# A change to a kernel

A Trainium2 kernel in Tile. Each change is traced through the code before it is run; then its result is given, and at the end why.

## The inputs

From the reference program:

~~~python
D_MODEL = 1024
BATCH = 1
SEQ = 256
DEPTH = 1
NSA_HEADS = 8
NSA_KV_GROUPS = 2
NSA_HEAD_DIM = 64
NSA_WIDTH = NSA_HEADS * NSA_HEAD_DIM
NSA_KV_WIDTH = NSA_KV_GROUPS * NSA_HEAD_DIM
CMP_LEN = 32
CMP_STRIDE = 16
CMP_HIDDEN = 256
SEL_BLOCK = 64
SEL_TOPN = 16
WINDOW = 512
Q_BLOCK = 128
ROPE_THETA = 500000.0
ROPE_DIM = NSA_HEAD_DIM // 4
RET_HEADS = 4
RET_QK_DIM = 128
RET_V_DIM = 256
RET_QK_WIDTH = RET_HEADS * RET_QK_DIM
RET_V_WIDTH = RET_HEADS * RET_V_DIM
RET_CHUNK = 128
RET_ROPE_BASE = 10000.0
RMS_EPS = 1e-6
GN_EPS = 1e-6
PROJ_SIZES = (
    NSA_WIDTH,
    NSA_KV_WIDTH,
    NSA_KV_WIDTH,
    NSA_KV_WIDTH,
    NSA_KV_WIDTH,
    NSA_KV_WIDTH,
    NSA_KV_WIDTH,
    NSA_HEADS * 3,
    NSA_WIDTH,
    RET_QK_WIDTH,
    RET_QK_WIDTH,
    RET_V_WIDTH,
    RET_V_WIDTH,
    D_MODEL,
    D_MODEL,
)
PROJ_TOTAL = sum(PROJ_SIZES)
N_MEM = 256
SSD_EXPAND = 2
D_INNER = SSD_EXPAND * D_MODEL
SSD_HEAD_DIM = 64
SSD_HEADS = D_INNER // SSD_HEAD_DIM
def setup_inputs(seed=0):
    out = dict(first_inputs(seed))
    for name, value in second_inputs(seed + 1).items():
        if name != "x":
            out[name + "_2"] = value
    return out
def setup_inputs(seed=0):
    import zlib
    import numpy as np
    out = dict(_drawn_inputs(seed))
    spreads = {}
    factors = {'b_nsa_gate': 3.271,
     'cmp_pe_k': 8.0,
     'cmp_pe_v': 6.053,
     'norm_mix_2': 2.699,
     'conv_b_2': 3.283,
     'ssd_norm_2': 3.26,
     'q_a_norm_2': 8.0,
     'kv_a_norm_2': 6.017,
     'norm_xattn_2': 8.0,
     'norm_mem_2': 8.0,
     'b_router_group_2': 29.56,
     'b_router_expert_2': 34.92,
     'norm_final_2': 7.885,
     'd_skip_2': 3.025,
     'norm_moe_2': 8.0}
    for name, (base, spread) in spreads.items():
        noise = np.random.default_rng([zlib.crc32(name.encode()), seed]).standard_normal(out[name].shape)
        drawn = base * np.exp(spread * noise) if base else spread * noise
        out[name] = jnp.asarray(drawn.astype(out[name].dtype))
    for name, factor in factors.items():
        out[name] = (out[name] * factor).astype(out[name].dtype)
    return out
~~~

## The kernel

This version passes the check below. Parts that the changes do not touch are left out, as marked.

~~~python
import math
from contextlib import ExitStack
import numpy as np
import concourse.bacc as bacc
import concourse.bass as bass
import concourse.tile as tile
from concourse import mybir
from concourse.bass_utils import run_bass_kernel_spmd
F32 = mybir.dt.float32
F32R = mybir.dt.float32r
I32 = mybir.dt.int32
AF = mybir.ActivationFunctionType
OP = mybir.AluOpType
AX = mybir.AxisListType
PSUM = bass.MemoryType.PSUM
# ... lines 16 to 21 stand in the diff
        self.at, self.parts, self.n = {}, [], 0
    def add(self, name, a):
        a = np.asarray(a)
        a = a.reshape(a.shape[0], -1)
        self.at[name] = (self.n, a.shape[1])
        self.n += a.shape[1]
        self.parts.append(a)
    def array(self):
        return np.ascontiguousarray(np.concatenate(self.parts, axis=1))
def constants():
    c = Packer()
    f = np.float32
    i = np.arange(P)
    c.add("tri", (i[:, None] <= i[None, :]).astype(f))
# ... lines 36 to 38 left out
    c.add("cm", np.concatenate([np.zeros((P, P), f), diag], axis=1))
# ... lines 40 to 43 left out
    pos = np.arange(256, dtype=f)
    ninv = (f(1.0) / (f(500000.0) ** (np.arange(0, 16, 2, dtype=f) / f(16)))).astype(f)
    nang = (pos[:, None] * ninv[None, :]).astype(f)
    rinv = (f(1.0) / (f(10000.0) ** np.linspace(0.0, 1.0, 64, dtype=f))).astype(f)
    rang = (pos[:, None] * rinv[None, :]).astype(f)
# ... lines 49 to 73 left out
def prepare(inp):
# ... lines 75 to 100 left out
    z, xbc, dt, qa, ckv, kr, gs, gm = (w[:, off[i]:off[i + 1]] for i in range(8))
# ... lines 102 to 118 left out
    w2 = [f[n].reshape(2, P, 64).transpose(1, 0, 2) for n in ("cmp_w2_k", "cmp_w2_v")]
# ... lines 120 to 127 left out
    wr = cat([g["w_router_group"], g["w_router_expert"]], axis=1)
# ... lines 129 to 140 left out
class K:
    def __init__(self, tc, t, at, dump=None):
        self.tc, self.nc, self.t, self.at = tc, tc.nc, t, at
        self.dump = dump or (lambda name, ap: None)
# ... lines 145 to 148 left out
    def sb(self, tag, shape, dt=F32):
        return self.pools[tag].tile(shape, dt, tag=tag, name=self.nm(tag))
    def ps(self, tag, shape):
        return self.pools[tag].tile(shape, F32, tag=tag, name=self.nm(tag))
    def c(self, name, which="cst"):
        o, n = self.at[which][name]
        return self.tiles[which][:, o:o + n]
    def piece(self, name, i, kc, n):
        nc = self.nc
        s = self.sb("w4", [P, kc, n])
        nc.sync.dma_start(out=s.rearrange("p k n -> p (k n)"), in_=self.t[name][i])
        h = self.sb("hl", [P, 2, kc, n], F32R)
        src = s.rearrange("p k n -> p (k n)")
# ... lines 162 to 168 left out
        mm(ps, l[0], r[0], start=first, stop=False)
        mm(ps, l[0], r[1], start=False, stop=False)
        mm(ps, l[1], r[0], start=False, stop=last)
    def tokmaj(self, name, i0, np_, kc, n, x, evac, tag="pa"):
        ps = [self.ps(tag, [P, 512])[:, :n] for _ in range(2)]
# ... lines 174 to 189 left out
        ps = [self.ps(tag, [P, 2, 256]) for _ in range(2)]
# ... lines 191 to 206 left out
        for _ in g:
            pass
    @staticmethod
    def weave(script, main):
        for s in script:
            if isinstance(s, int):
                for _ in range(s):
                    next(main, None)
            else:
                s()
# ... lines 217 to 224 left out
    def split(self, hi, lo, src, scale=None):
        nc = self.nc
        if scale is None:
            nc.scalar.activation(hi, src, AF.Copy)
            nc.vector.tensor_tensor(lo, src, hi.bitcast(F32), OP.subtract)
        else:
            nc.scalar.activation(hi, src, AF.Copy, scale=scale)
            nc.vector.scalar_tensor_tensor(lo, src, scale, hi.bitcast(F32), OP.mult, OP.subtract)
# ... lines 233 to 235 left out
    def rstd(self, ss, n):
        m = ss.shape[1]
        v = self.sb("sm", [P, 2, m])
        self.nc.vector.tensor_scalar(v[:, 0], ss, 1.0 / n, EPS, OP.mult, OP.add)
        self.nc.gpsimd.tensor_tensor(v[:, 1], v[:, 0], self.mhalf[:, :m], OP.pow)
        return v[:, 1]
    def sumsq(self, src, acc, junk):
        self.nc.scalar.activation(junk, src, AF.Square, accum_out=acc)
    def transposes(self, src, blocks, tag="pb"):
        ps = self.ps(tag, [P, len(blocks), 256])
# ... lines 246 to 249 left out
    def scaled(self, x):
        nc = self.nc
        xn = self.sb("a8", [P, 2, 1024])
        for t in range(2):
            ss = self.sb("sm", [P, 1])
# ... lines 255 to 258 left out
    def turns(self, h, xn, gain, tag="pb"):
# ... lines 260 to 266 left out
    def normed(self, x, gain):
        xn = self.scaled(x)
        h = self.sb("a16", [P, 2, 8, 256], F32R)
# ... lines 270 to 272 left out
    def rope(self, out, x, heads, half, cos, sin):
        nc = self.nc
        cb = cos[:, None, :].to_broadcast([P, heads, half])
        sb = sin[:, None, :].to_broadcast([P, heads, half])
        x1, x2 = x[:, :, 0:half], x[:, :, half:2 * half]
        t1 = self.sb("a2", [P, 2, heads, half])
        tt = nc.vector.tensor_tensor
# ... lines 280 to 285 left out
    def softmax(self, ps, n, keys, scale, mask, factor=None):
        nc = self.nc
        s = self.sb("a2", [P, n, keys])
        p = self.sb("a2", [P, n, keys])
# ... lines 290 to 302 left out
    def turned(self, p, t, pt):
        nc = self.nc
        if t == 0:
            tp = self.ps("pb", [P, 2, P])
            for b in range(2):
                nc.tensor.transpose(tp[:, b], p[:, b], self.ident)
            nc.scalar.activation(pt[:, :, 0:P], tp, AF.Copy)
        else:
            tp = self.ps("pb", [P, 2, 256])
            for b in range(2):
                for kt in range(2):
                    nc.tensor.transpose(tp[:, b, kt * P:(kt + 1) * P], p[:, b, kt * P:(kt + 1) * P], self.ident)
            nc.scalar.activation(pt[:, :, P:384], tp, AF.Copy)
    def run(self):
        self.pools, self.tiles = {}, {}
        with ExitStack() as outer:
            self.run_in(outer)
    def run_in(self, outer):
        tc, nc, t = self.tc, self.nc, self.t
        def pool(tag, bufs, ctx=outer, **kw):
            self.pools[tag] = ctx.enter_context(tc.tile_pool(name=tag, bufs=bufs, **kw))
        pool("one", 1)
        one = self.pools["one"]
        self.x0 = one.tile([P, 2, 1024], F32, tag="x0", name="x0")
        for i in range(2):
            nc.sync.dma_start(out=self.x0[:, i], in_=t["x"][:, i * 1024:(i + 1) * 1024])
        self.ident = one.tile([P, P], F32, tag="ident", name="ident")
        nc.scalar.dma_start(out=self.ident, in_=t["ident"])
        for which in ("vec", "cst"):
            n = t[which].shape[1]
            self.tiles[which] = one.tile([P, n], F32, tag=which, name=which)
            nc.scalar.dma_start(out=self.tiles[which], in_=t[which])
        n = t["row"].shape[1]
        self.tiles["row"] = one.tile([P, n], F32, tag="row", name="row")
        nc.scalar.dma_start(out=self.tiles["row"], in_=t["row"][0].partition_broadcast(P))
        self.mhalf = one.tile([P, 8], F32, tag="mhalf", name="mhalf")
        nc.gpsimd.memset(self.mhalf, -0.5)
        pool("dram", 1, space=bass.MemoryType.DRAM)
        pool("pa", 3, space=PSUM)
# ... lines 342 to 356 stand in the diff
        x = [self.x0[:, 0], self.x0[:, 1]]
        hh = self.normed(x, self.c("gpre", "vec"))
        h = self.chunks(hh)
        ncos, nsin = (self.c(n).rearrange("p (t d) -> p t d", t=2) for n in ("ncos", "nsin"))
        kcv = self.sb("a4", [P, 2, 512])
        def ev_k(t, ps):
            nc.scalar.activation(kcv[:, t], ps, AF.Copy)
            self.rope(kcv[:, t, 0:384].rearrange("p (g d) -> p g d", g=6), ps[:, 0:384].rearrange("p (g d) -> p g d", g=6),
                      6, 8, ncos[:, t], nsin[:, t])
        vsw = self.sb("a2", [P, 2, 256])
        gate = self.sb("a1", [P, 2, 24])
        def ev_v(t, ps):
            nc.scalar.activation(vsw[:, t], ps[:, 0:256], AF.Copy)
            nc.vector.tensor_tensor(gate[:, t], ps[:, 256:280], self.c("bgate", "row"), OP.add)
            nc.scalar.activation(gate[:, t], gate[:, t], AF.Tanh, scale=0.5)
            nc.vector.tensor_scalar(gate[:, t], gate[:, t], 0.5, 0.5, OP.mult, OP.add)
        qn = self.sb("a4", [P, 2, 512])
        def ev_q(t, ps):
            nc.scalar.activation(qn[:, t], ps, AF.Copy)
# ... lines 376 to 378 left out
        zn = self.sb("a4", [P, 4, 256])
        def ev_zn(j, ps):
            tz = self.sb("a2", [P, 2, 256])
            nc.scalar.activation(tz, ps, AF.Tanh, scale=0.5)
# ... lines 383 to 385 left out
        def ev_r(i):
            def ev(t, ps):
                if t == 0:
                    qk.append(self.sb("a4", [P, 2, 512]))
# ... lines 390 to 395 left out
                    s[key] = self.sb("a8", [P, 8, 256])
# ... lines 397 to 406 left out
                tz = self.sb("a2", [P, 512])
# ... lines 408 to 421 left out
        def late():
# ... lines 423 to 428 left out
        main = early()
# ... lines 430 to 433 left out
        onT = self.sb("a8", [P, 2, 4, 256], F32R)
# ... lines 435 to 438 left out
        main = late()
# ... lines 440 to 442 left out
        oR = self.sb("a16", [P, 2, 8, 256], F32R)
        og = s["og"]
        main = last()
# ... lines 446 to 458 left out
        npost = self.sb("a4", [P, 1024])
        nc.sync.dma_start(out=npost, in_=self.t["npost"][0].partition_broadcast(P))
        def ev_out(t, ps, xx):
            xn = xx[:, t]
            ss = self.sb("sm", [P, 2])
            for b in range(2):
                self.sumsq(ps[b], ss[:, b:b + 1], xn[:, 512 * b:512 * b + 512])
            s1 = self.sb("sm", [P, 1])
# ... lines 467 to 472 left out
        mem = self.sb("a8", [P, 2, 1024])
# ... lines 474 to 476 left out
            self.mh = self.sb("a16", [P, 2, 8, 256], F32R)
            for f in self.turns(self.mh, xm, self.c("norm_mem", "vec"), "pa"):
                f()
        acc = self.merge_out("wro", self.chunks(oR), 4, ta, tb, "wout", memory)
        xx = self.sb("a8", [P, 2, 1024])
# ... lines 482 to 484 left out
    def merge_out(self, wy, y, npc, ga, tb, wo, between=None):
        nc = self.nc
        mg = self.sb("a16", [P, 2, 8, 256], F32R)
        for nt in range(2):
            def ev(j, p, nt=nt):
                u = self.sb("a2", [P, 2, 256])
# ... lines 491 to 497 left out
        acc = [[self.ps("pb", [P, 512]) for _ in range(2)] for _ in range(2)]
# ... lines 499 to 510 left out
    def retention(self, qk, s):
        nc = self.nc
        T, at = [], []
        st = {}
        def turn(i):
            def f():
                q = self.sb("a4", [P, 4, 256])
# ... lines 518 to 528 left out
                ps = self.ps("pb", [P, 384])
                nc.tensor.matmul(ps[:, 0:256], kT[:, hh, 0:P], qT[:, hh], start=True, stop=True)
                nc.tensor.matmul(ps[:, 256:384], kT[:, hh, P:256], qT[:, hh, P:256], start=True, stop=True)
                a = self.sb("a2", [P, 384])
# ... lines 533 to 535 left out
        def outs(t, hp):
            def f():
# ... lines 538 to 540 left out
                po = self.ps("pb", [P, 2, 256])
# ... lines 542 to 547 left out
                bn = self.sb("sm", [P, 2, 6])
                mv = self.sb("sm", [P, 2, 2])
# ... lines 550 to 559 left out
    def compress(self, s):
# ... lines 561 to 565 left out
                f = self.sb("a2", [P, 16, 2, 16])
# ... lines 567 to 581 left out
                    a = self.sb("w4", [P, 4, 256])
# ... lines 583 to 594 left out
        def gelu():
            ht = self.ps("pb", [P, 2, 64])
            for j in range(2):
                nc.tensor.matmul(ht[:, j], s["hs"][:, j * P:(j + 1) * P], self.c("ssum"), start=True, stop=True)
            ge = s["ge"] = self.sb("a2", [P, 3, 2, 64])
# ... lines 600 to 611 left out
        def project():
            gv, rep = s["ge"][:, 2], s["rep"]
            w2 = self.c("cw2", "vec").rearrange("p (s j d) -> p s j d", s=2, j=2)
            kp = self.ps("pb", [P, 16])
# ... lines 616 to 624 left out
                vp = self.ps("pb", [P, 64])
                for j in range(2):
                    nc.tensor.matmul(vp, rep[:, j, g].rearrange("p r c -> p (r c)"), w2[:, 1, j], start=(j == 0), stop=(j == 1))
                z = self.sb("a1", [P, 4, 64])
# ... lines 629 to 631 left out
    def nsa(self, kcv, qn, vsw, gate):
        nc = self.nc
        scale = 64 ** -0.5
        cadd = self.c("cmpadd").rearrange("p (t c) -> p t c", t=2)
        c01 = self.c("cmp01").rearrange("p (t c) -> p t c", t=2)
        oT = self.sb("a4", [P, 4, 256])
# ... lines 638 to 646 left out
                a = self.sb("a2", [P, 2, 256])
# ... lines 648 to 653 left out
            q = self.sb("a4", [P, 4, 256])
# ... lines 655 to 663 left out
                ps = [self.ps("pb", [P, 4, 16]) for _ in range(2)]
# ... lines 665 to 668 left out
                pc = self.sb("a1", [P, 8, 32])
                nc.gpsimd.memset(pc, 0.0)
                sc = self.sb("a1", [P, 8, 16])
# ... lines 672 to 683 left out
                pcp = self.ps("pb", [P, 2, P])
# ... lines 685 to 688 left out
        def rows(hh, g, t):
# ... lines 690 to 695 left out
                ps = self.ps("pb", [P, 2, n])
# ... lines 697 to 701 left out
        def turn(hh, g, t):
# ... lines 703 to 705 left out
        def out(hh):
            def f():
                po = self.ps("pb", [P, 256])
# ... lines 709 to 722 left out
                for i in range(n):
                    for g in range(2):
                        sl, l, r = ops[g][i]
# ... lines 726 to 728 left out
        flow = [(hh, g, t) for hh in range(4) for g in range(2) for t in range(2)]
        build, h0, h1, h2, h3, gelu, project = self.compress(s)
# ... lines 731 to 744 left out
    def trig(self):
        nc, one = self.nc, self.pools["one"]
# ... lines 747 to 769 left out
    def block2(self):
        nc = self.nc
        vec = lambda n: self.c(n, "vec")
        self.trig()
        xn = self.scaled([self.x0[:, 0], self.x0[:, 1]])
        mk = self.memory_keys()
        for _ in range(5):
            next(mk)
        uu = self.sb("a16", [P, 2, 8, 256], F32R)
        u = self.chunks(uu)
        self.weave([x for f in self.turns(uu, xn, vec("norm_mix")) for x in (f, 1)], mk)
        self.finish(mk)
        qan = self.sb("a4", [P, 2, 384])
        ckn = self.sb("a2", [P, 2, 256])
        kpe = self.sb("st", [P, 2, 32])
        dtr = self.sb("st", [P, 2, 32])
        def ev_a(t, ps):
            ss = self.sb("sm", [P, 1])
# ... lines 788 to 792 left out
        def ev_c(t, ps):
            ss = self.sb("sm", [P, 1])
# ... lines 795 to 809 left out
        def tile_z(g):
            def f():
                z = s["z", g] = self.sb("a4", [P, 4, 256])
                def ev(j, ps):
                    th = self.sb("a2", [P, 2, 256])
# ... lines 815 to 821 left out
                    s[key] = self.sb("a8", [P, 8, 256])
# ... lines 823 to 845 left out
        main = stream()
# ... lines 847 to 853 left out
        half = self.pools["one"].tile([P, 2, 16], F32, tag="half", name="half")
# ... lines 855 to 866 left out
            self.mh = self.sb("a16", [P, 2, 8, 256], F32R)
            nc.sync.dma_start(out=self.mh.bitcast(F32), in_=self.mt)
        acc = self.merge_out("wso", y, 8, s["ga"], s["tb"], "wo", memory)
# ... lines 870 to 874 left out
    def steps(self, v):
        nc = self.nc
        keep = self.pools["one"].tile([P, 3, 64], F32, tag="steps", name="steps")
        m, a, an = (keep[:, i] for i in range(3))
        s = {}
        def softplus():
            w = s["w"] = self.sb("a2", [P, 6, 64])
            vv = v.rearrange("p t h -> p (t h)")
            ab, uu, w1, ln, d, dt = (w[:, i] for i in range(6))
# ... lines 884 to 902 left out
            ps = self.ps("pb", [P, 64])
# ... lines 904 to 909 left out
            pt = self.ps("pb", [64, P])
            nc.tensor.transpose(pt, a, self.ident)
            at = self.sb("a1", [64, P])
# ... lines 913 to 916 left out
    def conv(self, nt, u, blk, out):
# ... lines 918 to 920 left out
        def ev(j, ps):
            th = self.sb("a2", [P, 2, 256])
# ... lines 923 to 932 left out
    def mla(self, qan, ckn, kpe, steps):
        nc = self.nc
        vec = lambda n: self.c(n, "vec")
        oT = self.sb("a16", [P, 2, 8, 256], F32R)
        s = {}
        def tsplit(x, n, gain):
            h = self.sb("a8", [P, 2, n, 256], F32R)
# ... lines 940 to 947 left out
            ps = self.ps("pb", [32, 256])
# ... lines 949 to 967 left out
                o = self.sb("a8", [96, 8, 256])
# ... lines 969 to 983 left out
        def rows(hf, pr, t):
# ... lines 985 to 988 left out
                ps = self.ps("pb", [P, 2, n])
# ... lines 990 to 995 left out
        def turn(hf, pr, t):
# ... lines 997 to 999 left out
        def out(hf, pr):
            def f():
                po = self.ps("pb", [P, 256])
# ... lines 1003 to 1012 left out
        flow = [(hf, pr, t) for hf in range(2) for pr in range(4) for t in range(2)]
# ... lines 1014 to 1027 left out
    def ssd(self, g, s, dth, half, ys, need_z):
        nc = self.nc
        dsk, gain = half[:, 0], half[:, 1]
# ... lines 1031 to 1038 left out
            cps = self.ps("pb", [P, 384])
# ... lines 1040 to 1065 left out
                ps = self.ps("pb", [P, 512])
# ... lines 1067 to 1075 left out
        def outs(j):
            def f():
                xd, xe, dec, moff, xs = v["xd"], v["xe"], v["dec"], v["moff"], s["xs", g]
                po = self.ps("pb", [P, 2, 256])
# ... lines 1080 to 1100 left out
        def norm():
            s1 = self.sb("a1", [P, 256])
            nc.vector.tensor_reduce(out=s1, in_=v["sq"].rearrange("p b n -> p n b"), axis=AX.X, op=OP.add)
            pr = self.ps("pb", [P, 2])
# ... lines 1105 to 1107 left out
            dg = self.sb("a1", [P, 2, P])
            pd = self.ps("pb", [P, 256])
# ... lines 1110 to 1113 left out
            v["y"] = self.sb("a8", [P, 2, 4, 256], F32R)
        def final(j):
            def f():
                z, y = s["z", g], v["y"]
                for k in (2 * j, 2 * j + 1):
                    nc.vector.scalar_tensor_tensor(z[:, k], z[:, k], gain[:, 4 * g + k:4 * g + k + 1], v["pd"], OP.mult, OP.mult)
                c = slice(2 * j, 2 * j + 2)
                self.split(y[:, 0, c], y[:, 1, c], z[:, c])
                if j == 1:
                    ys.append(self.chunks(y))
                    self.dump(f"ys{g}", y[:, 0])
# ... lines 1125 to 1128 left out
    def memory_keys(self):
        nc = self.nc
        self.mt = self.pools["dram"].tile([P, 2, 8, 256], F32, tag="mt", name="mt")
        nc.sync.dma_start(out=self.mt, in_=self.mh.bitcast(F32))
        kT = self.sb("a8", [P, 8, 256])
        for nt in range(2):
            def ev(j, ps, nt=nt):
                nc.scalar.activation(kT[:, 4 * nt + 2 * j:4 * nt + 2 * j + 2], ps, AF.Copy)
            yield from self.featmaj("wxkv", 4 * nt, 4, 2, self.chunks(self.mh), ev)
        self.mk = self.pools["dram"].tile([P, 8, 256], F32, tag="mk", name="mk")
        nc.sync.dma_start(out=self.mk, in_=kT)
    def memory_values(self, vv):
        nc = self.nc
        for nt in range(2):
            def ev(t, ps, nt=nt):
                nc.scalar.activation(vv[:, t, 512 * nt:512 * nt + 512], ps, AF.Copy)
            yield from self.tokmaj("wxkv", 8 + 4 * nt, 4, 2, 512, self.chunks(self.mh), ev)
# ... lines 1146 to 1151 stand in the diff
        for _ in range(5):
            next(mv)
        hh = self.sb("a16", [P, 2, 8, 256], F32R)
        h = self.chunks(hh)
        self.weave([x for f in self.turns(hh, xn, vec("norm_xattn")) for x in (f, 1)], mv)
        self.finish(mv)
        kT = self.sb("a8", [P, 8, 256])
        nc.sync.dma_start(out=kT, in_=self.mk)
        qT = self.sb("a8", [P, 8, 256])
        def queries():
            for nt in range(2):
                def ev_q(j, ps, nt=nt):
                    nc.scalar.activation(qT[:, 4 * nt + 2 * j:4 * nt + 2 * j + 2], ps, AF.Copy)
                yield from self.featmaj("wxq", 4 * nt, 4, 2, h, ev_q)
        scale = 256 ** -0.5
        oT = self.sb("a16", [P, 2, 8, 256], F32R)
        s = {}
        def rows(hp, t):
            ps = self.ps("pb", [P, 2, 256])
# ... lines 1171 to 1174 left out
            p = self.sb("a2", [P, 2, 256])
            st = self.sb("st", [P, 3, 2])
            nc.vector.tensor_reduce(out=st[:, 0], in_=ps, axis=AX.X, op=OP.max)
            nc.vector.tensor_scalar(st[:, 0], st[:, 0], -scale, None, OP.mult)
            for b in range(2):
                nc.scalar.activation(p[:, b], ps[:, b], AF.Exp, bias=st[:, 0, b:b + 1], scale=scale,
                                     accum_out=st[:, 1, b:b + 1])
            nc.vector.reciprocal(st[:, 2], st[:, 1])
# ... lines 1183 to 1185 left out
        def turn(hp, t):
            p = s.pop((hp, t))
            if t == 0:
                s["pt", hp] = [self.sb("a4", [P, 2, 2, 256])]
            tp = self.ps("pb", [P, 2, 256])
            for b in range(2):
                for kt in range(2):
                    nc.tensor.transpose(tp[:, b, kt * P:(kt + 1) * P], p[:, b, kt * P:(kt + 1) * P], self.ident)
            nc.scalar.activation(s["pt", hp][0][:, :, :, t * P:(t + 1) * P], tp.rearrange("p b (k n) -> p b k n", k=2), AF.Copy)
        def out(hp):
            pt = s["pt", hp][0]
            for b in range(2):
                hd = 2 * hp + b
                po = self.ps("pb", [P, 2, 256])
                for db in range(2):
                    c = slice(hd * 256 + db * P, hd * 256 + db * P + P)
                    for kt in range(2):
                        nc.tensor.matmul(po[:, db], vv[:, kt, c], pt[:, b, kt], start=(kt == 0), stop=(kt == 1))
                c = slice(2 * hd, 2 * hd + 2)
# ... lines 1205 to 1217 stand in the diff
        out(1)
        self.into(acc, "wxo", self.chunks(oT), (2, 3))
        for t in range(2):
            for half in range(2):
                c = slice(512 * half, 512 * half + 512)
                nc.vector.tensor_tensor(self.x0[:, t, c], acc[t][half], self.x0[:, t, c], OP.add)
# ... lines 1224 to 1266 stand in the diff
            red(out=mx, in_=v, axis=AX.X, op=OP.max)
            tt(hot, v, mx[:, :, None].to_broadcast([P, 2, n]), OP.is_equal)
            cand = self.sb("sm", [P, 2, n])
            idx = self.sb("sm", [P, 2])
            ib = io[:, None, 0:n].to_broadcast([P, 2, n])
            stt(cand, hot, -64.0, ib, OP.mult, OP.add)
            red(out=idx, in_=cand, axis=AX.X, op=OP.min)
            ts(idx, idx, 64.0, None, OP.add)
            tt(hot, ib, idx[:, :, None].to_broadcast([P, 2, n]), OP.is_equal)
        rt = self.sb("m1", [P, 256])
        o = [0]
        def tmp(*shape):
            n = int(np.prod(shape))
# ... lines 1280 to 1372 stand in the diff
        tt, ts, stt, red = nc.vector.tensor_tensor, nc.vector.tensor_scalar, nc.vector.scalar_tensor_tensor, nc.vector.tensor_reduce
        w = self.sb("m1", [P, 5, 32])
        cnt, ng, ca, cb, cx = (w[:, i] for i in range(5))
        ps = self.ps("pb", [P, 32])
        for t in range(2):
            nc.tensor.matmul(ps, self.c("ones"), cho[:, t], start=(t == 0), stop=(t == 1))
        nc.vector.tensor_copy(cnt, ps)
        ts(ng, cnt, 32.0, None, OP.is_gt)
        for r in range(2, 8):
            stt(ng, cnt, 32.0 * r, ng, OP.is_gt, OP.add)
        nc.vector.tensor_copy(ca, ng)
        for d in (1, 2, 4, 8, 16):
            nc.vector.tensor_copy(cb[:, 0:d], ca[:, 0:d])
            tt(cb[:, d:], ca[:, d:], ca[:, :32 - d], OP.add)
            ca, cb = cb, ca
        tt(cx, ca, ng, OP.subtract)
        ints = self.sb("m1", [P, 2, 1], I32)
        nc.vector.tensor_copy(ints[:, 0], ca[:, 31:32])
        it = self.sb("m1", [P, 1])
        nc.vector.memset(it, 0.0)
        rounds = nc.values_load(ints[0:1, 0, 0:1], min_val=0, max_val=15)
        with tc.For_i(0, rounds):
            v = self.sb("m1", [P, 6, 32])
            hot, j1, j2 = v[:, 0], v[:, 1], v[:, 2]
            one = v[:, 3:5].rearrange("p a b -> p (a b)")
            ts(hot, ca, it, None, OP.is_gt)
            ts(j1, cx, it, None, OP.is_gt)
            tt(hot, hot, j1, OP.subtract)
            tt(j1, hot, io, OP.mult)
# ... lines 1402 to 1409 stand in the diff
            nc.sync.dma_start(out=wd.rearrange("p k n -> p (k n)"), in_=self.t["wdn"][bass.ds(e, 1)].rearrange("o p n -> p (o n)"))
            tt(j1, hot, cx, OP.mult)
            red(out=one[:, 1:2], in_=j1, axis=AX.X, op=OP.add)
            tt(one[:, 1:2], it, one[:, 1:2], OP.subtract)
            ts(one[:, 1:2], one[:, 1:2], 1.0, 32.0, OP.add, OP.mult)
            sel = self.sb("m1", [P, 2, 32], F32R)
            for t in range(2):
                tt(j1, hot, pos[:, t], OP.mult)
                red(out=one[:, 2 + t:3 + t], in_=j1, axis=AX.X, op=OP.add)
                tt(j2, hot, cmb[:, t], OP.mult)
                red(out=one[:, 4 + t:5 + t], in_=j2, axis=AX.X, op=OP.add)
                tt(one[:, 2 + t:3 + t], one[:, 2 + t:3 + t], one[:, 1:2], OP.subtract)
                ts(sel[:, t], io, one[:, 2 + t:3 + t], None, OP.is_equal)
            nc.vector.tensor_scalar(it, it, 1.0, None, OP.add)
            ps = self.ps("pb", [P, 8, 32])
            for c in range(8):
                cs = slice(c * P, c * P + P)
                for i, (src, t) in enumerate(((th, 0), (tl, 0), (th, 1), (tl, 1))):
                    nc.tensor.matmul(ps[:, c], src[:, t, cs], sel[:, t], start=(i == 0), stop=(i == 3))
            xg = self.sb("m1", [P, 8, 32])
            tt(xg, ps, self.c("norm_moe", "vec")[:, :, None].to_broadcast([P, 8, 32]), OP.mult)
            pg = self.ps("pb", [32, 512])
            for k in range(8):
                nc.tensor.matmul(pg, xg[:, k], wu[k // 4][:, k % 4], start=(k == 0), stop=(k == 7))
            pw = self.ps("pb", [32, 2])
            s32 = sel.bitcast(F32)
            for t in range(2):
                nc.tensor.matmul(pw[:, 0:1], s32[:, t], one[:, 4 + t:5 + t], start=(t == 0), stop=(t == 1))
            cw = self.sb("sm", [32, 1])
            ts(cw, pw[:, 0:1], 0.5, None, OP.mult)
            a = self.sb("m1", [32, 256])
            nc.scalar.activation(a, pg[:, 0:256], AF.Tanh, scale=0.5)
            stt(a, a, 1.0, pg[:, 0:256], OP.add, OP.mult)
            stt(a, a, cw, pg[:, 256:512], OP.mult, OP.mult)
            pa = self.ps("pb", [P, 2, 32])
            for k in range(2):
                nc.tensor.transpose(pa[:, k], a[:, k * P:(k + 1) * P], self.ident[0:32, 0:32])
            aT = self.sb("m1", [P, 2, 32])
            nc.vector.tensor_copy(aT, pa)
            pT = self.ps("pb", [32, 256])
            for t in range(2):
# ... lines 1451 to 1471 stand in the diff
            nc.tensor.matmul(pw, s32[:, t], cmb[:, t, 4 * q:4 * q + 4], start=(t == 0), stop=(t == 1))
        wj = self.sb("sm", [P, 4])
        cw = self.sb("sm", [P, 1])
        nc.vector.scalar_tensor_tensor(wj, pw, 0.5, self.c("quad"), OP.mult, OP.mult, accum_out=cw)
        pT = self.ps("pb", [P, 256])
        for t in range(2):
            nc.tensor.transpose(pT[:, t * P:(t + 1) * P], s32[:, t], self.ident)
        sT = self.sb("m1", [P, 256], F32R)
        nc.vector.tensor_copy(sT, pT)
        pg = self.ps("pb", [P, 512])
        for k in range(8):
            for e in range(4):
                nc.tensor.matmul(pg[32 * e:32 * e + 32], xg[:, k, 32 * e:32 * e + 32], up[4 * (k // 4) + e][:, k % 4],
                                 start=(k == 0), stop=(k == 7))
        a = self.sb("m1", [P, 256])
        nc.scalar.activation(a, pg[:, 0:256], AF.Tanh, scale=0.5)
        nc.vector.scalar_tensor_tensor(a, a, 1.0, pg[:, 0:256], OP.add, OP.mult)
        nc.vector.scalar_tensor_tensor(a, a, cw, pg[:, 256:512], OP.mult, OP.mult)
        pa = self.ps("pb", [P, 2, P])
        for k in range(2):
            nc.tensor.transpose(pa[:, k], a[:, k * P:(k + 1) * P], self.ident)
        aT = self.sb("m1", [P, 2, P])
        nc.vector.tensor_copy(aT, pa)
        y = self.sb("m8", [P, 2, 1024], F32R)
        for half in range(2):
            c = slice(512 * half, 512 * half + 512)
            py = self.ps("pb", [P, 512])
            for k in range(2):
                for e in range(4):
                    nc.tensor.matmul(py[32 * e:32 * e + 32], aT[:, k, 32 * e:32 * e + 32], dn[e][:, k, c],
                                     start=(k == 0), stop=(k == 1))
            self.split(y[:, 0, c], y[:, 1, c], py)
            for t in range(2):
                for i in range(2):
                    nc.tensor.matmul(acc[t][half], sT[:, t * P:(t + 1) * P], y[:, i, c],
                                     start=(q == 0 and i == 0), stop=(q == 7 and i == 1))
def build(arrays, at, dumps=None, upto=None):
# ... lines 1509 to 1512 left out
    with tile.TileContext(nc) as tc:
        dump = None
        if dumps is not None:
            def dump(name, ap):
                d = nc.dram_tensor(f"dbg_{name}", list(ap.shape), F32, kind="ExternalOutput").ap()
                dumps.append(name)
                nc.sync.dma_start(out=d, in_=ap.bitcast(F32) if ap.dtype == F32R else ap)
# ... lines 1520 to 1522 left out
    arrays, at = prepare(inputs)
# ... lines 1524 to 1526 left out
~~~

## The check

Each version is built for the chip and then run in the instruction-level simulator with its race detector on. The run must end, and the outputs must be finite and agree with the reference within bounds. A version can fail by a data race, a semaphore race, a deadlock, NaN or inf, wrong values, a read of memory that it has not written, or a refusal by the build. The simulator fills memory that was never written with NaN and refuses most reads of bytes that still belong to an earlier tile. Tile gives a tile its slot at its first write; tiles of one tag take their slots in the order in which the code first writes them, while other ready work may be reordered; a deadlock over slots is found when the kernel is built.

## Change 1, to the kernel above

~~~diff
--- before.py
+++ after.py
@@ -16,6 +16,7 @@
 P = 128
 NEG = -1.0e30
 EPS = 1e-6
+NA, NB = 9, 9
 HEAD_ORDER = [0, 4, 1, 5, 2, 6, 3, 7]
 class Packer:
     def __init__(self):
@@ -342,15 +343,24 @@
         pool("pb", 5, space=PSUM)
         for tag, bufs in (("sm", 10), ("st", 6)):
             pool(tag, bufs)
-        with ExitStack() as ctx:
-            for tag, bufs in (("w4", 5), ("hl", 4), ("a16", 2), ("a2", 9), ("a1", 6), ("a8", 7), ("a4", 9)):
+        with ExitStack() as late, ExitStack() as ctx:
+            for tag, bufs in (("w4", 5), ("hl", 4), ("a16", 2)):
                 pool(tag, bufs, ctx)
-            self.block1()
-            self.block2()
-            self.cross()
-        with ExitStack() as ctx:
-            for tag, bufs in (("m8", 8), ("m4", 2), ("m1", 10), ("we", 14)):
-                pool(tag, bufs, ctx, reuse_waits="tile")
+            with ExitStack() as mid:
+                for tag, bufs in (("a2", 9), ("a1", 6), ("a8", 7), ("a4", 9)):
+                    pool(tag, bufs, mid, side="right")
+                self.block1()
+                self.block2()
+            pool("wa", NA, late, side="right", reuse_waits="tile")
+            self.weights = self.experts()
+            self.ahead = []
+            with ExitStack() as mid:
+                for tag, bufs in (("a8", 4), ("a4", 2), ("a2", 2)):
+                    pool(tag, bufs, mid, reuse_waits="tile")
+                self.cross()
+            ctx.close()
+            for tag, bufs in (("th", 2), ("m8", 3), ("keep", 1), ("m1", 10), ("sl", 2), ("wb", NB)):
+                pool(tag, bufs, late, reuse_waits="tile")
             self.moe()
     def block1(self):
         nc = self.nc
@@ -1146,6 +1156,9 @@
     def cross(self):
         nc = self.nc
         vec = lambda n: self.c(n, "vec")
+        self.wr = self.pools["one"].tile([P, 8, 36], F32, tag="wr", name="wr")
+        nc.vector.tensor_tensor(self.wr, vec("wr").rearrange("p (k n) -> p k n", k=8),
+                                vec("norm_moe")[:, :, None].to_broadcast([P, 8, 36]), OP.mult)
         xn = self.scaled([self.x0[:, 0], self.x0[:, 1]])
         vv = self.sb("a8", [P, 2, 1024])
         mv = self.memory_values(vv)
@@ -1205,13 +1218,16 @@
                 self.split(oT[:, 0, c], oT[:, 1, c], po)
         main = queries()
         do = lambda f, *a: lambda: f(*a)
-        self.weave([5, do(rows, 0, 0), 1, do(rows, 0, 1), 1, do(turn, 0, 0), 1, do(turn, 0, 1)], main)
+        get = self.fetch
+        self.weave([1, get, 1, get, 1, get, 1, get, 1, do(rows, 0, 0), get, 1, do(rows, 0, 1), get, 1, do(turn, 0, 0), get,
+                    1, do(turn, 0, 1), get], main)
         self.finish(main)
         rows(1, 0)
         rows(1, 1)
         out(0)
         acc = [[self.ps("pa", [P, 512]), self.ps("pa", [P, 512])], [self.ps("pa", [P, 512]), self.ps("pb", [P, 512])]]
         self.into(acc, "wxo", self.chunks(oT), (0,))
+        self.fetch(NA - len(self.ahead))
         turn(1, 0)
         turn(1, 1)
         self.into(acc, "wxo", self.chunks(oT), (1,))
@@ -1224,43 +1240,34 @@
         self.dump("h2", self.x0)
     def moe(self):
         nc = self.nc
-        vec = lambda n: self.c(n, "vec")
-        gain = vec("norm_moe")
         x = self.x0
-        loads = self.experts()
-        ahead = [next(loads) for _ in range(14)]
-        def slab():
-            w = ahead.pop(0)
-            n = next(loads, None)
-            if n is not None:
-                ahead.append(n)
-            return w
+        self.fetch(NA + NB - len(self.ahead) - 1)
+        th = self.sb("th", [P, 2, 1024], F32R)
+        tl = self.sb("th", [P, 2, 1024], F32R)
         xn = self.sb("m8", [P, 2, 1024])
-        th = self.sb("m8", [P, 2, 1024], F32R)
-        tl = self.sb("m8", [P, 2, 1024], F32R)
+        tT = self.sb("m8", [P, 2, 8, P])
+        wr = self.wr
+        lg = self.sb("m1", [P, 2, 36])
         for t in range(2):
             ss = self.sb("sm", [P, 1])
             self.sumsq(x[:, t], ss, xn[:, t])
             r = self.rstd(ss, 1024)
             nc.vector.tensor_scalar(xn[:, t], x[:, t], r, None, OP.mult)
-        tT = self.sb("m8", [P, 8, 256])
-        for c in range(0, 8, 2):
-            ps = self.ps("pb", [P, 2, 256])
-            for t in range(2):
-                for b in range(2):
-                    nc.tensor.transpose(ps[:, b, t * P:(t + 1) * P], xn[:, t, (c + b) * P:(c + b + 1) * P], self.ident)
-            for b in range(2):
-                nc.scalar.activation(tT[:, c + b], ps[:, b], AF.Copy, scale=gain[:, c + b:c + b + 1])
-        for t in range(2):
-            self.split(th[:, t], tl[:, t], xn[:, t])
-        wr = vec("wr").rearrange("p (k n) -> p k n", k=8)
-        lg = self.sb("m1", [P, 2, 36])
-        for t in range(2):
+            for c in range(0, 8, 4):
+                ps = self.ps("pb", [P, 4, P])
+                for b in range(4):
+                    nc.tensor.transpose(ps[:, b], xn[:, t, (c + b) * P:(c + b + 1) * P], self.ident)
+                if c == 0:
+                    nc.scalar.activation(tT[:, t, c:c + 4], ps, AF.Copy)
+                else:
+                    nc.vector.tensor_copy(tT[:, t, c:c + 4], ps)
             ps = self.ps("pb", [P, 36])
             for k in range(8):
-                nc.tensor.matmul(ps, tT[:, k, t * P:(t + 1) * P], wr[:, k], start=(k == 0), stop=(k == 7))
+                nc.tensor.matmul(ps, tT[:, t, k], wr[:, k], start=(k == 0), stop=(k == 7))
             nc.vector.tensor_tensor(lg[:, t], ps, self.c("br", "row"), OP.add)
         self.dump("lg", lg)
+        for t in range(2):
+            nc.scalar.activation(th[:, t], xn[:, t], AF.Copy)
         io = self.c("iota32")
         tt, ts, stt, red = nc.vector.tensor_tensor, nc.vector.tensor_scalar, nc.vector.scalar_tensor_tensor, nc.vector.tensor_reduce
         def first_max(v, n, mx, hot):
@@ -1280,93 +1287,118 @@
             a = rt[:, o[0]:o[0] + n]
             o[0] += n
             return a if len(shape) == 1 else a.rearrange("p (a b) -> p a b", a=shape[0])
+        keep = self.sb("keep", [P, 3, 2, 32])
+        cho, cmb, pos = (keep[:, i] for i in range(3))
         gmx, ghot = tmp(2), tmp(2, 4)
         first_max(lg[:, :, 0:4], 4, gmx, ghot)
-        ge, gs, gw = tmp(2, 4), tmp(2), tmp(2)
-        tt(ge, lg[:, :, 0:4], gmx[:, :, None].to_broadcast([P, 2, 4]), OP.subtract)
-        nc.scalar.activation(ge, ge, AF.Exp)
-        red(out=gs, in_=ge, axis=AX.X, op=OP.add)
-        nc.vector.reciprocal(gw, gs)
+        gb = ghot[:, :, :, None].to_broadcast([P, 2, 4, 8])
         em = self.sb("m1", [P, 2, 4, 8])
-        for t in range(2):
-            tt(em[:, t], lg[:, t, 4:36].rearrange("p (g e) -> p g e", g=4), ghot[:, t][:, :, None].to_broadcast([P, 4, 8]), OP.mult)
+        tt(em, lg[:, :, 4:36].rearrange("p t (g e) -> p t g e", g=4), gb, OP.mult)
         ein = tmp(2, 8)
         red(out=ein, in_=em.rearrange("p t g e -> p t e g"), axis=AX.X, op=OP.add)
         m1, m2, h1, h2 = tmp(2), tmp(2), tmp(2, 8), tmp(2, 8)
         first_max(ein, 8, m1, h1)
         stt(ein, h1, -3.0e38, ein, OP.mult, OP.add)
         first_max(ein, 8, m2, h2)
-        w1, w2 = tmp(2), tmp(2)
-        tt(w2, m2, m1, OP.subtract)
-        nc.scalar.activation(w2, w2, AF.Exp)
-        ts(w1, w2, 1.0, None, OP.add)
-        nc.vector.reciprocal(w1, w1)
-        tt(w1, w1, gw, OP.mult)
-        tt(w2, w2, w1, OP.mult)
         both, wgt = tmp(2, 8), tmp(2, 8)
         tt(both, h1, h2, OP.add)
-        tt(h1, h1, w1[:, :, None].to_broadcast([P, 2, 8]), OP.mult)
-        tt(h2, h2, w2[:, :, None].to_broadcast([P, 2, 8]), OP.mult)
-        tt(wgt, h1, h2, OP.add)
-        cho = self.sb("m1", [P, 2, 32])
-        cmb = self.sb("m1", [P, 2, 32])
         for t in range(2):
-            gb = ghot[:, t][:, :, None].to_broadcast([P, 4, 8])
-            tt(cho[:, t].rearrange("p (g e) -> p g e", g=4), gb, both[:, t:t + 1].to_broadcast([P, 4, 8]), OP.mult)
-            tt(cmb[:, t].rearrange("p (g e) -> p g e", g=4), gb, wgt[:, t:t + 1].to_broadcast([P, 4, 8]), OP.mult)
-        self.dump("cmb", cmb)
+            tt(cho[:, t].rearrange("p (g e) -> p g e", g=4), gb[:, t], both[:, t:t + 1].to_broadcast([P, 4, 8]), OP.mult)
         pp = self.ps("pb", [P, 3, 32])
         nc.tensor.matmul(pp[:, 0], self.c("stri"), cho[:, 0], start=True, stop=True)
         nc.tensor.matmul(pp[:, 1], self.c("stri"), cho[:, 1], start=True, stop=False)
         nc.tensor.matmul(pp[:, 1], self.c("ones"), cho[:, 0], start=False, stop=True)
-        pos = self.sb("m1", [P, 2, 32])
+        for t in range(2):
+            tt(tl[:, t], xn[:, t], th[:, t].bitcast(F32), OP.subtract)
         stt(pos, cho, -4096.0, pp[:, 0:2], OP.mult, OP.add)
         ts(pos, pos, 4096.0, None, OP.add)
-        sel = self.sb("m8", [P, 2, 32, 32], F32R)
-        for e in range(4):
-            for t in range(2):
-                es = slice(8 * e, 8 * e + 8)
-                tt(sel[:, t, es], pos[:, t, es][:, :, None].to_broadcast([P, 8, 32]), io[:, None, :].to_broadcast([P, 8, 32]), OP.is_equal)
         acc = [[self.ps("pa", [P, 512]), self.ps("pa", [P, 512])], [self.ps("pa", [P, 512]), self.ps("pb", [P, 512])]]
-        xg = None
+        gain = self.c("norm_moe", "vec")
         for q in range(8):
             if q % 2 == 0:
+                sel = self.sb("sl", [P, 2, 8, 32], F32R)
+                for t in range(2):
+                    es = slice(4 * q, 4 * q + 8)
+                    tt(sel[:, t], pos[:, t, es][:, :, None].to_broadcast([P, 8, 32]), io[:, None, :].to_broadcast([P, 8, 32]),
+                       OP.is_equal)
                 xg = self.sb("m8", [P, 8, 256])
                 for c in range(0, 8, 2):
                     ps = self.ps("pb", [P, 2, 256])
                     for b in range(2):
                         cs = slice((c + b) * P, (c + b + 1) * P)
                         for i, (src, t) in enumerate(((th, 0), (tl, 0), (th, 1), (tl, 1))):
-                            nc.tensor.matmul(ps[:, b], src[:, t, cs], sel[:, t, 4 * q:4 * q + 8].rearrange("p e s -> p (e s)"),
+                            nc.tensor.matmul(ps[:, b], src[:, t, cs], sel[:, t].rearrange("p e s -> p (e s)"),
                                              start=(i == 0), stop=(i == 3))
                     for b in range(2):
                         nc.scalar.activation(xg[:, c + b], ps[:, b], AF.Copy, scale=gain[:, c + b:c + b + 1])
-            self.quad(q, slab, xg[:, :, (q % 2) * P:(q % 2) * P + P], sel[:, :, 4 * q:4 * q + 4], cmb, acc)
+            if q == 0:
+                ge, gs, gw = tmp(2, 4), tmp(2), tmp(2)
+                tt(ge, lg[:, :, 0:4], gmx[:, :, None].to_broadcast([P, 2, 4]), OP.subtract)
+                nc.scalar.activation(ge, ge, AF.Exp)
+                red(out=gs, in_=ge, axis=AX.X, op=OP.add)
+                nc.vector.reciprocal(gw, gs)
+                w1, w2 = tmp(2), tmp(2)
+                tt(w2, m2, m1, OP.subtract)
+                nc.scalar.activation(w2, w2, AF.Exp)
+                ts(w1, w2, 1.0, None, OP.add)
+                nc.vector.reciprocal(w1, w1)
+                tt(w1, w1, gw, OP.mult)
+                tt(w2, w2, w1, OP.mult)
+                tt(h1, h1, w1[:, :, None].to_broadcast([P, 2, 8]), OP.mult)
+                tt(h2, h2, w2[:, :, None].to_broadcast([P, 2, 8]), OP.mult)
+                tt(wgt, h1, h2, OP.add)
+                for t in range(2):
+                    tt(cmb[:, t].rearrange("p (g e) -> p g e", g=4), gb[:, t], wgt[:, t:t + 1].to_broadcast([P, 4, 8]), OP.mult)
+                self.dump("cmb", cmb)
+            j = 4 * (q % 2)
+            self.quad(q, xg[:, :, 32 * j:32 * j + P], sel[:, :, j:j + 4], cmb, acc)
+            if q == 3:
+                self.overflow(cho, pos, cmb, th, tl)
+        nf = self.sb("m8", [P, 1024])
+        nc.scalar.dma_start(out=nf, in_=self.t["nfin"][0].partition_broadcast(P))
+        y = self.sb("m8", [P, 2, 1024])
+        for half in range(2):
+            c = slice(512 * half, 512 * half + 512)
+            for t in range(2):
+                tt(x[:, t, c], acc[t][half], x[:, t, c], OP.add)
         for t in range(2):
+            ss = self.sb("sm", [P, 2])
             for half in range(2):
                 c = slice(512 * half, 512 * half + 512)
-                tt(x[:, t, c], acc[t][half], x[:, t, c], OP.add)
-        self.overflow(cho, pos, cmb, th, tl)
-        nf = self.sb("m4", [P, 1024])
-        nc.scalar.dma_start(out=nf, in_=self.t["nfin"][0].partition_broadcast(P))
-        for t in range(2):
-            y = self.sb("m4", [P, 1024])
-            ss = self.sb("sm", [P, 1])
-            self.sumsq(x[:, t], ss, y)
-            r = self.rstd(ss, 1024)
-            stt(y, x[:, t], r, nf, OP.mult, OP.mult)
-            nc.sync.dma_start(out=self.t["out"][0, t * P:(t + 1) * P], in_=y)
+                self.sumsq(x[:, t, c], ss[:, half:half + 1], y[:, t, c])
+            tt(ss[:, 0:1], ss[:, 0:1], ss[:, 1:2], OP.add)
+            r = self.rstd(ss[:, 0:1], 1024)
+            for half in range(2):
+                c = slice(512 * half, 512 * half + 512)
+                stt(y[:, t, c], x[:, t, c], r, nf[:, c], OP.mult, OP.mult)
+                (nc.sync if half else nc.scalar).dma_start(out=self.t["out"][0, t * P:(t + 1) * P, c], in_=y[:, t, c])
     def experts(self):
+        nc = self.nc
+        n = 0
         for q in range(8):
-            for i in range(2):
+            for i in range(3):
+                w = []
                 for e in range(4):
-                    w = self.sb("we", [P, 4, 512])
-                    self.nc.sync.dma_start(out=w.rearrange("p k n -> p (k n)"), in_=self.t["wgu"][2 * (4 * q + e) + i])
-                    yield w
+                    w.append(self.sb("wa" if n % (NA + NB) < NA else "wb", [P, 2048]))
+                    n += 1
+                    if i == 2 and q == 7:
+                        continue
+                    nc.sync.dma_start(out=w[e], in_=self.t["wgu"][2 * (4 * q + e) + i] if i < 2 else self.t["wdn"][4 * q + e])
+                    yield w[e]
+        for half in range(2):
+            c = slice(512 * half, 512 * half + 512)
             for e in range(4):
-                w = self.sb("we", [P, 2, 1024])
-                self.nc.sync.dma_start(out=w.rearrange("p k n -> p (k n)"), in_=self.t["wdn"][4 * q + e])
-                yield w
+                src = self.t["wdn"][28 + e].rearrange("p (k n) -> p k n", k=2)
+                nc.sync.dma_start(out=w[e].rearrange("p (k n) -> p k n", k=2)[:, :, c], in_=src[:, :, c])
+        yield from w
+    def fetch(self, n=1):
+        for _ in range(n):
+            w = next(self.weights, None)
+            if w is not None:
+                self.ahead.append(w)
+    def slab(self):
+        self.fetch()
+        return self.ahead.pop(0)
     def overflow(self, cho, pos, cmb, th, tl):
         nc, tc = self.nc, self.tc
         io = self.c("iota32")
@@ -1402,8 +1434,8 @@
             red(out=one[:, 0:1], in_=j1, axis=AX.X, op=OP.add)
             nc.vector.tensor_copy(ints[:, 1], one[:, 0:1])
             e = nc.values_load(ints[0:1, 1, 0:1], engines=[mybir.EngineType.SP], min_val=0, max_val=31)
-            wu = [self.sb("we", [P, 4, 512]) for _ in range(2)]
-            wd = self.sb("we", [P, 2, 1024])
+            wu = [self.sb("m8", [P, 4, 512]) for _ in range(2)]
+            wd = self.sb("m8", [P, 2, 1024])
             gu = self.t["wgu"].rearrange("(e i) p n -> e i p n", i=2)
             for i in range(2):
                 nc.sync.dma_start(out=wu[i].rearrange("p k n -> p (k n)"), in_=gu[bass.ds(e, 1), i].rearrange("o p n -> p (o n)"))
@@ -1451,21 +1483,21 @@
                 nc.tensor.transpose(pT[:, t * P:(t + 1) * P], s32[:, t], self.ident)
             sT = self.sb("m1", [32, 256])
             nc.vector.tensor_copy(sT, pT)
-            y = self.sb("m4", [32, 1024])
             for half in range(2):
                 c = slice(512 * half, 512 * half + 512)
                 py = self.ps("pb", [32, 512])
                 for k in range(2):
                     nc.tensor.matmul(py, aT[:, k], wd[:, k, c], start=(k == 0), stop=(k == 1))
-                nc.vector.tensor_copy(y[:, c], py)
+                y = self.sb("sl", [32, 512])
+                nc.vector.tensor_copy(y, py)
                 for t in range(2):
-                    po = self.ps("pa", [P, 512])
-                    nc.tensor.matmul(po, sT[:, t * P:(t + 1) * P], y[:, c], start=True, stop=True)
+                    po = self.ps("pb", [P, 512])
+                    nc.tensor.matmul(po, sT[:, t * P:(t + 1) * P], y, start=True, stop=True)
                     tt(self.x0[:, t, c], po, self.x0[:, t, c], OP.add)
-    def quad(self, q, slab, xg, sel, cmb, acc):
-        nc = self.nc
-        up = [slab() for _ in range(8)]
-        dn = [slab() for _ in range(4)]
+    def quad(self, q, xg, sel, cmb, acc):
+        nc = self.nc
+        up = [self.slab().rearrange("p (k n) -> p k n", k=4) for _ in range(8)]
+        dn = [self.slab().rearrange("p (k n) -> p k n", k=2) for _ in range(4)]
         s32 = sel.bitcast(F32).rearrange("p t e s -> p t (e s)")
         pw = self.ps("pb", [P, 4])
         for t in range(2):
~~~

### Trace

1. Hunks, in order:
- `NA, NB = 9, 9`.
- `run_in`: pools split between the two sides. `a2, a1, a8, a4` sit on the right for blocks 1 and 2. `wa` (9) follows on the right, small `a8, a4, a2` serve `cross`, and then `th, m8, keep, m1, sl, wb` open after `ctx.close()`.
- `cross`: new tile `self.wr`, and prefetch calls inside the weave.
- `moe`: router reordered; `keep` holds `cho, cmb, pos`; `sel` is built per pair in `sl`; overflow moves to q == 3; new tail.
- `experts`/`fetch`/`slab`: 96 slabs over `wa` and `wb`, the last four loaded by halves.
- `overflow`: `we` becomes `m8`, `y` goes to `sl`, `po` moves from `pa` to `pb`.
- `quad`: slabs are viewed through rearrange.

2. Space, per partition. In block 1, `w4` 5x4, `hl` 4x8, `a16` 2x16, `a2` 9x2, `a1` 6x1, `a8` 7x8 and `a4` 9x4 sum to 200 KiB, before and after (taking `w4` and `hl` from a kc=2, n=512 piece). In `cross`: 20+32+32 + 72 + 32+8+4 = 200 KiB. In `moe`: `wa` 72, `wb` 72, `th` 16, `m8` 24, `m1` 10, `sl` 4 and `keep` 0.75 give 198.75 KiB. Only `wr` in `one` is added on top, 8*36*4 = 1152 bytes. The size of `one` rests on constants that are left out, so the absolute total cannot be formed. The phases match the old peak to within 1152 bytes.

3. Does any tile outlive its pool? `cross` reads `self.mh`, a tile of `a16`, which stays open in `ctx`; `self.mk`, which is DRAM; and `x0`, `wr`, which are in `one`. `vv`, `kT`, `qT` and `xn` are created in `cross` with the new `a8`. That is four tiles for four slots. `pt` for hp 0 and 1 takes both `a4` slots. `p` takes two `a2` slots: p(0,0) and p(0,1) are transposed by `turn` before `rows(1, 0)` is traced. Closing order on the left is `mid`, then `ctx`, so nesting holds; `wa` is alone on the right. Lines 1171-1174 and 1183-1185 are left out and are not judged.

4. Prefetch counts. The weave advances `main` five times before `rows`, as the old `5` did, then again between the steps. `get` is called 4+4 = 8 times, then `self.fetch(NA - len(self.ahead))` adds one, so n = 0..8, all `wa`. `moe` fetches 18-9-1 = 8, n = 9..16, with `wb` open by then. The first `slab()` fetches n = 17 (ninth `wb` slot) and pops 0. The second fetches n = 18, `wa` slot 0.

5. Can n = 18 deadlock, since its DMA is traced before the matmuls that read slab 0? Its write waits for slab 0's release. Quad 0 reads slabs 0..11, all loaded among the first 18, and nothing that quad 0 needs sits behind the blocked DMA: the SP queue carries only later slabs there. Middle trip: quad 3 pops 36..47 and has fetched through n = 64, whose slot was slab 46's. Quad 3 itself releases that one.

6. Last trip: n = 92 to 95 get `wa` slots (92 % 18 = 2). The `continue` skips their DMA, and the half loop then writes both column halves of each before `yield from w`. They displace slabs 74..77, operands of quad 6, which are already loaded. First writes run e = 0..3 in tile order. Each column is written before `dn[e][:, k, c]`. Yields total 92 + 4 = 96 = 8*12, so `pop(0)` never meets an empty list.

7. Overflow inside the q loop. Accumulation in `acc` is still open: three `pa` banks and one `pb`. `po` in `pa` would have found no slot; the diff moves it to `pb`, where four slots remain. Inside the body, `pg` and `pw` overlap, `py` and `po` overlap, and never more than four are needed. The Trainium skill's PSUM page says a start flag clears written bits only in its own 2 KiB bank, so `start=True` in other banks leaves the `acc` sums intact, and quad 4 goes on accumulating correctly.

8. Does the loop starve for SBUF? Each round takes `wu`, `wu`, `wd`: three `m8` slots. Before it, the q=2 `xg` and the `y` of quads 2 and 3 are fully read by quad 3, and `xn`, `tT` are long dead, so three are free. `sl`: two `y` tiles of 2 KiB; both `sel` tiles are dead after quad 3. `m1`: `w, ints, it, v, sel, xg, a, aT, sT` is nine of ten; `lg`, `rt`, `em` have their last reads in the q == 0 block. `th`, `tl`, `keep` are in pools that nothing else rotates.

9. Prefetched slabs 48..64 may still be in flight at the `For_i`. Their semaphores must survive the back-edge reset. Tile owns all semaphores, the reset comes after a drain and barrier, and every slot those DMAs need is released before the loop, so no wait inside the loop can block them. No printed line breaks this; it is the least covered spot.

10. Router values. Old: transposed rows scaled by `gain`, then `wr`. New: gain folded into `self.wr`, written in `cross` with `[:, :, None]` over 36 columns, where row p of block k takes gain[p, k]. The products agree up to rounding. `tT[:, t, k]` is [128 features, 128 tokens], K = 128, matching `wr[:, k]`. `ps` [P, 4, P] is 2 KiB, one bank. `th` by ScalarE Copy and `tl = xn - th` repeat `split`.

11. The operand `gb` [P, 2, 4, 8] has three free dims. The skill's DVE page names the two-tensor layout as three 3-D patterns, so it fits. `cho` needs only `gb` and `both`; `cmb` is written at q == 0 before `quad` 0 reads it. `rt` uses 110 of 256 columns, in a different order. `gmx`, `m1`, `m2`, `h1`, `h2` are not overwritten between. `pos` is ready before the first `sel`.

12. `sel` and `xg` indices: q=0 covers experts 0-7, q=2 covers 8-15, q=6 covers 24-31. With j = 0 or 4, `xg[:, :, 32*j:32*j+P]` is columns 0-127 or 128-255, matching `sel[:, :, j:j+4]`. `sl` has two slots, and q=4 reuses one after quads 0-3.

13. Tail: `nf` and `y` take `m8` slots freed by the quad 6 and 7 tiles. Overflow has already added into `x0`, and `acc` is added once afterwards. The square sums of both halves are written, added, then passed to `rstd`. The junk in `y` is overwritten before its DMA, and each output half is written once, on two queues to disjoint columns.

14. Weighing: no fault was found. The riskiest new access is the slab traffic across the overflow loop, together with PSUM held open there. It is closed by `po = self.ps("pb", [P, 512])` and by slab 64 needing only slab 46's slot. Remaining doubt is the unseen size of `one` and the builder's handling of live prefetches at the loop. The forecast is a pass.

Verdict before the run: it passes the check (chance of passing: 80 in 100).

### Result

The version deadlocked.

~~~text
DeadlockException: Deadlock detected!
Tile pb_1235_8684 (needed by I-8631, BassTileLoopBlock from kernel.py::1426) is waiting for a slot of tag 'pb' of pool 'pb' (bufs=5); only 1 of that tag's slots is held (by pb_1117_8045), but this control-flow block can't start until as many are free as its body uses.
Tile wb_1260_8819 (needed by I-8820, InstDMACopy from kernel.py::1386) is waiting for a slot of tag 'wb' of pool 'wb' (bufs=9); all of that tag's slots are held by wb_1185_8387, wb_1186_8389, wb_1187_8391, wb_1188_8393, wb_1189_8395, wb_1202_8481, wb_1212_8501, wb_1213_8503, wb_1259_8817.
Tile wa_1266_8831 (needed by I-8832, InstDMACopy from kernel.py::1386) is waiting for a slot of tag 'wa' of pool 'wa' (bufs=9); all of that tag's slots are held by wa_1203_8483, wa_1204_8485, wa_1205_8487, wa_1206_8489, wa_1207_8491, wa_1208_8493, wa_1209_8495, wa_1210_8497, wa_1211_8499.
If the tiles on a line above must be live at the same time, raise bufs= for their tag or give some of them another tag.
  line 1556, in kernel: nc = build(arrays, at)
  line 1545, in build: with tile.TileContext(nc) as tc:
~~~

## Trying a fix

The message's first line belongs to the `For_i` block of `overflow`: it needs a `pb` slot while one of five is held, by pb_1117. That tile is `acc[1][1]`, open from quad 0 to quad 7. The body writes eleven `pb` tiles (`ps, pg, pw, pa, pT`, two `py`, four `po`), so it claims all five slots at entry; step 7 counted live tiles only. The change set this off by moving the loop to q == 3. The `wb` and `wa` lines follow: their holders await quads 4 and 5 behind the loop. A repair must keep all of `acc` outside the body's tag. Returning `po` to `pa` cannot, and seven `pb` tiles would remain. Banks split four and four for `moe` alone leave the earlier phases alone.

~~~diff
--- before.py
+++ after.py
@@ -340,9 +340,9 @@
         nc.gpsimd.memset(self.mhalf, -0.5)
         pool("dram", 1, space=bass.MemoryType.DRAM)
-        pool("pa", 3, space=PSUM)
-        pool("pb", 5, space=PSUM)
         for tag, bufs in (("sm", 10), ("st", 6)):
             pool(tag, bufs)
         with ExitStack() as late, ExitStack() as ctx:
+            pool("pa", 3, ctx, space=PSUM)
+            pool("pb", 5, ctx, space=PSUM)
             for tag, bufs in (("w4", 5), ("hl", 4), ("a16", 2)):
                 pool(tag, bufs, ctx)
@@ -360,4 +360,6 @@
                 self.cross()
             ctx.close()
+            pool("pa", 4, late, space=PSUM, reuse_waits="tile")
+            pool("pb", 4, late, space=PSUM, reuse_waits="tile")
             for tag, bufs in (("th", 2), ("m8", 3), ("keep", 1), ("m1", 10), ("sl", 2), ("wb", NB)):
                 pool(tag, bufs, late, reuse_waits="tile")
@@ -1313,5 +1315,5 @@
         stt(pos, cho, -4096.0, pp[:, 0:2], OP.mult, OP.add)
         ts(pos, pos, 4096.0, None, OP.add)
-        acc = [[self.ps("pa", [P, 512]), self.ps("pa", [P, 512])], [self.ps("pa", [P, 512]), self.ps("pb", [P, 512])]]
+        acc = [[self.ps("pa", [P, 512]) for _ in range(2)] for _ in range(2)]
         gain = self.c("norm_moe", "vec")
         for q in range(8):
~~~

All four `acc` tiles now sit in `pa`, which the loop body never uses, and the four `pb` slots are free once quad 3 and the count are done. Eight PSUM banks remain in use in each phase. The body also fills `m8` (three) and `sl` (two), whose earlier tiles are dead by then; `m1` needs nine of ten. The risks are reopening PSUM pools under old names and the prefetches in flight across the loop. A pass is likelier than not. Chance of passing: 77 in 100.

The patched version passed the check.

The pass confirms that the loop can start once `acc` is outside its tag. The patch cures the fault: overflow stays at q == 3 and the `po` tiles stay in `pb`. It gives up one `pb` slot in `moe` before quad 0 opens `acc`. The try's "must" is too strong: by the rule in the message, a body that uses no more `pb` tiles than are free could also start with `acc[1][1]` left in `pb`. No run tested apart the reopening of the pools or the choice of `reuse_waits="tile"`; the patched version was not run on a chip.

## Why change 1 failed

The message states the rule: a control-flow block starts only when as many slots of a tag are free as its body uses. A slot whose release depends on work that must come after the block cannot come free in time. Before the change, `self.overflow` followed the adds of `acc` into `x`, so no accumulator held a slot at its entry.

On a chip. The build stops while the instructions are being ordered, so no program exists and nothing reaches a chip.

The trace in hindsight. Step 7 went wrong: "never more than four are needed". It granted that "four slots remain", as if the loop's tiles could take slots one at a time. The block's entry condition was assumed, not checked.

Step 9 looked at semaphores across the loop and said "no wait inside the loop can block them"; it did not ask what the loop itself waits for at its start. Step 14 then named `po = self.ps("pb", [P, 512])` as the closing line, though it adds four tiles to the very tag that is short.

The counts in steps 2, 4, 5, 6 and 11 recount correctly. Step 8 has one slip that did not matter: `em` is last read by `red(out=ein, in_=em.rearrange("p t g e -> p t e g"), axis=AX.X, op=OP.add)`, before the q loop and not in the q == 0 block, so its slot is free even earlier than the step says. The patched version passed with the body's `m8`, `sl` and `m1` tiles unchanged, which agrees with step 8's conclusion.

To carry over. When a change leaves a dynamic loop or another control-flow block in front of the last use of a long-lived tile, count every tag the body uses against the slots still held at its entry, as if each tile of that tag in the body needed its own slot at once, up to `bufs`. Peak overlap inside the body is not enough.
